# Second feed-forward: forming the combined weight blocks on the Vector engine instead of GpSimd

A Trainium2 kernel in raw Bass, reviewed for correctness before it was run.

## The reference

~~~python
import math
import jax
import jax.numpy as jnp
from jax import lax
import numpy as np
D_MODEL = 1024
BATCH = 1
SEQ = 512
DEPTH = 2
DEC_BATCH = 1
DEC_SEQ = 256
PAST_LEN = 128
GRID_W = 64
HEAD_DIM = 64
D_MIX = D_MODEL
A_HEADS = 4
A_DIM = A_HEADS * HEAD_DIM
A_LORA_W = 32
A_LORA_A = 32
A_LORA_G = 64
B_HEADS = 8
B_DIM = B_HEADS * HEAD_DIM
NA_KH_MAX = 8
NA_KW = 16
C_DIM = D_MIX - A_DIM - B_DIM
C_GROUPS = C_DIM // HEAD_DIM
HY_ORDER = 2
HY_BANDS = 16
HY_EMB = 1 + 2 * HY_BANDS
HY_FF = 64
HY_FAST_DECAY_PCT = 0.3
HY_SLOW_DECAY_PCT = 1.5
HY_TARGET = 1e-2
D_FF = 2816
NORM_EPS = 1e-5
GN_EPS = 64e-5
A_COLS = 3 * A_DIM + 2 * A_LORA_W + 2 * A_LORA_A + A_LORA_G
B_COLS = 3 * B_DIM
C_COLS = (HY_ORDER + 1) * C_DIM
N_PROJ = A_COLS + B_COLS + C_COLS
kernel_name = 'hybrid_bidir_rwkv7_natten2d_hyena_encoder'
def rms_norm(x, g):
    xf = x.astype(jnp.float32)
    y = xf * lax.rsqrt(jnp.mean(xf * xf, axis=-1, keepdims=True) + NORM_EPS)
    return (y * g.astype(jnp.float32)).astype(x.dtype)
def group_rms_norm(x, g, n_groups):
    xf = x.astype(jnp.float32)
    xg = xf.reshape(xf.shape[:-1] + (n_groups, xf.shape[-1] // n_groups))
    y = xg * lax.rsqrt(jnp.mean(xg * xg, axis=-1, keepdims=True) + NORM_EPS)
    return y.reshape(xf.shape) * g.astype(jnp.float32)
def swiglu(x, w_in, w_out):
    gate, up = jnp.split(x @ w_in, 2, axis=-1)
    return (jax.nn.silu(gate) * up) @ w_out
def shift_prev(x):
    return jnp.pad(x, ((0, 0), (1, 0), (0, 0)))[:, :-1]
def shift_next(x):
    return jnp.pad(x, ((0, 0), (0, 1), (0, 0)))[:, 1:]
def wkv7_scan(r, decay, k, v, kk, a, reverse):
    bsz, _, n_h, n = r.shape
    def step(s, inp):
        r_t, w_t, k_t, v_t, kk_t, a_t = inp
        s = (s * w_t[:, :, None, :]
             - jnp.einsum('bhij,bhj->bhi', s, kk_t)[..., None] * (kk_t * a_t)[:, :, None, :]
             + v_t[..., None] * k_t[:, :, None, :])
        return s, jnp.einsum('bhij,bhj->bhi', s, r_t)
    xs = tuple(jnp.swapaxes(t, 0, 1) for t in (r, decay, k, v, kk, a))
    s0 = jnp.zeros((bsz, n_h, n, n), jnp.float32)
    _, o = lax.scan(step, s0, xs, reverse=reverse)
    return jnp.swapaxes(o, 0, 1)
def rwkv7_direction(r, decay, k, v, kk, a, r_k, ln_g, ln_b, reverse):
    o = wkv7_scan(r, decay, k, v, kk, a, reverse)
    mu = jnp.mean(o, axis=-1, keepdims=True)
    var = jnp.mean(jnp.square(o - mu), axis=-1, keepdims=True)
    o = (o - mu) * lax.rsqrt(var + GN_EPS) * ln_g + ln_b
    return o + jnp.sum(r * k * r_k, axis=-1, keepdims=True) * v
def rwkv7_mixer(p, lp):
    bsz, t_len, _ = p.shape
    p = p.astype(jnp.float32)
    p = p + lp['rwkv_mu'] * (0.5 * (shift_prev(p) + shift_next(p)) - p)
    cuts = [A_DIM, 2 * A_DIM, 3 * A_DIM, 3 * A_DIM + 2 * A_LORA_W,
            3 * A_DIM + 2 * A_LORA_W + 2 * A_LORA_A]
    r, k, v, wd, ad, gd = jnp.split(p, cuts, axis=-1)
    wd = wd.reshape(bsz, t_len, 2, A_LORA_W)
    ad = ad.reshape(bsz, t_len, 2, A_LORA_A)
    w_log = -jax.nn.softplus(-(lp['rwkv_w0'] + jnp.einsum('btdr,drc->btdc', jnp.tanh(wd), lp['rwkv_w_up']))) - 0.5
    decay = jnp.exp(-jnp.exp(w_log))
    a = jax.nn.sigmoid(lp['rwkv_a0'] + jnp.einsum('btdr,drc->btdc', ad, lp['rwkv_a_up']))
    g = jax.nn.sigmoid(gd) @ lp['rwkv_g_up']
    def heads(t):
        return t.reshape(t.shape[:-1] + (A_HEADS, HEAD_DIM))
    kk = heads(k * lp['rwkv_k_k'])
    kk = kk / jnp.maximum(jnp.sqrt(jnp.sum(kk * kk, axis=-1, keepdims=True)), 1e-12)
    k_dir = heads(k[:, :, None, :] * (1.0 + (a - 1.0) * lp['rwkv_k_a']))
    decay, a = heads(decay), heads(a)
    r, v = heads(r), heads(v)
    ln_g = lp['rwkv_ln_g'].reshape(A_HEADS, HEAD_DIM)
    ln_b = lp['rwkv_ln_b'].reshape(A_HEADS, HEAD_DIM)
    y_fwd = rwkv7_direction(r, decay[:, :, 0], k_dir[:, :, 0], v, kk, a[:, :, 0],
                            lp['rwkv_r_k'], ln_g, ln_b, False)
    y_bwd = rwkv7_direction(r, decay[:, :, 1], k_dir[:, :, 1], v, kk, a[:, :, 1],
                            lp['rwkv_r_k'], ln_g, ln_b, True)
    return (y_fwd + y_bwd).reshape(bsz, t_len, A_DIM) * g
def neighbourhood_attention(p, rpb):
    bsz, t_len, _ = p.shape
    rows = t_len // GRID_W
    kh = min(NA_KH_MAX, rows)
    q, k, v = jnp.split(p, 3, axis=-1)
    def grid(t):
        return t.reshape(bsz, rows, GRID_W, B_HEADS, HEAD_DIM)
    q = grid(q) * (HEAD_DIM ** -0.5)
    k, v = grid(k), grid(v)
    col = jnp.arange(GRID_W)
    col_start = jnp.clip(col - NA_KW // 2, 0, GRID_W - NA_KW)
    col_ok = (col[None, :] >= col_start[:, None]) & (col[None, :] < col_start[:, None] + NA_KW)
    dx_idx = jnp.clip(col[None, :] - col[:, None] + NA_KW - 1, 0, 2 * NA_KW - 2)
    def row_block(r):
        rs = jnp.clip(r - kh // 2, 0, rows - kh)
        kb = lax.dynamic_slice_in_dim(k, rs, kh, axis=1)
        vb = lax.dynamic_slice_in_dim(v, rs, kh, axis=1)
        qr = lax.dynamic_index_in_dim(q, r, axis=1, keepdims=False)
        dy_idx = rs + jnp.arange(kh) - r + NA_KH_MAX - 1
        bias = rpb[:, dy_idx[None, :, None], dx_idx[:, None, :]].astype(jnp.float32)
        s = jnp.einsum('bqhd,bkwhd->bhqkw', qr, kb).astype(jnp.float32) + bias
        s = jnp.where(col_ok[:, None, :], s, -jnp.inf)
        pr = jax.nn.softmax(s.reshape(bsz, B_HEADS, GRID_W, kh * GRID_W), axis=-1)
        pr = pr.reshape(s.shape).astype(vb.dtype)
        return jnp.einsum('bhqkw,bkwhd->bqhd', pr, vb)
    o = lax.map(row_block, jnp.arange(rows))
    return jnp.moveaxis(o, 0, 1).reshape(bsz, t_len, B_DIM)
def hyena_filters(seq_len, lp):
    f32 = jnp.float32
    t = jnp.linspace(0.0, 1.0, seq_len, dtype=f32)[:, None]
    w = 2.0 * math.pi * jnp.arange(seq_len, dtype=f32)[:, None] / seq_len
    f = jnp.linspace(1e-4, HY_BANDS - 1, HY_BANDS, dtype=f32)[None, :]
    z = jnp.concatenate([t, jnp.cos(f * w), -jnp.sin(f * w)], axis=-1)
    freq = lp['hy_sin_freq'].astype(f32)
    h = jnp.sin(freq * (z @ lp['hy_ff_w1'].astype(f32) + lp['hy_ff_b1'].astype(f32)))
    h = jnp.sin(freq * (h @ lp['hy_ff_w2'].astype(f32) + lp['hy_ff_b2'].astype(f32)))
    h = (h @ lp['hy_ff_w3'].astype(f32)).reshape(seq_len, 2, HY_ORDER, C_DIM)
    max_decay = math.log(HY_TARGET) / HY_FAST_DECAY_PCT
    min_decay = math.log(HY_TARGET) / HY_SLOW_DECAY_PCT
    deltas = jnp.linspace(min_decay, max_decay, C_DIM, dtype=f32)
    h = h * jnp.exp(-t * jnp.abs(deltas))[:, None, None, :]
    h_fwd, h_bwd = h[:, 0], h[:, 1]
    kern = jnp.concatenate([h_fwd, jnp.zeros((1, HY_ORDER, C_DIM), f32), jnp.flip(h_bwd[1:], axis=0)], axis=0)
    return kern / jnp.sum(jnp.abs(kern), axis=0, keepdims=True)
def fft_long_conv(u, kern_fft, seq_len):
    u_fft = jnp.fft.rfft(u, n=2 * seq_len, axis=1)
    return jnp.fft.irfft(u_fft * kern_fft[None], n=2 * seq_len, axis=1)[:, :seq_len]
def hyena_mixer(p, lp):
    seq_len = p.shape[1]
    cw = lp['hy_conv_w']
    p = shift_prev(p) * cw[0] + p * cw[1] + shift_next(p) * cw[2] + lp['hy_conv_b']
    v, x1, x2 = jnp.split(p.astype(jnp.float32), HY_ORDER + 1, axis=-1)
    kern_fft = jnp.fft.rfft(hyena_filters(seq_len, lp), axis=0)
    d_skip = lp['hy_bias'].astype(jnp.float32)
    z = x1 * (fft_long_conv(v, kern_fft[:, 0], seq_len) + v * d_skip[0])
    return x2 * (fft_long_conv(z, kern_fft[:, 1], seq_len) + z * d_skip[1])
def encoder_layer(x, lp):
    x = x + 0.5 * swiglu(rms_norm(x, lp['norm_ffn1']), lp['ffn1_w_in'], lp['ffn1_w_out'])
    h = rms_norm(x, lp['norm_mix'])
    proj = h @ lp['w_in']
    pa, pb, pc = jnp.split(proj, [A_COLS, A_COLS + B_COLS], axis=-1)
    ya = rwkv7_mixer(pa, lp)
    yb = group_rms_norm(neighbourhood_attention(pb, lp['na_rpb']), lp['na_out_norm'], B_HEADS)
    yc = group_rms_norm(hyena_mixer(pc, lp), lp['hy_out_norm'], C_GROUPS)
    mixed = jnp.concatenate([ya, yb, yc], axis=-1).astype(x.dtype)
    x = x + mixed @ lp['w_out']
    x = x + 0.5 * swiglu(rms_norm(x, lp['norm_ffn2']), lp['ffn2_w_in'], lp['ffn2_w_out'])
    return x
def encoder_trunk(x, params, final_norm):
    for layer in range(DEPTH):
        lp = {name: arr[layer] for name, arr in params.items()}
        x = encoder_layer(x, lp)
    return rms_norm(x, final_norm)
def setup_inputs(seed: int = 0) -> dict:
    key = jax.random.key(seed)
    ks = iter(jax.random.split(key, 40))
    f32 = jnp.float32
    L = DEPTH
    def normal(shape, scale):
        return jax.random.normal(next(ks), shape, f32) * scale
    def uniform(shape, lo, hi):
        return jax.random.uniform(next(ks), shape, f32, lo, hi)
    def gain(shape):
        return 1.0 + 0.05 * jax.random.normal(next(ks), shape, f32)
    return {
        'x_prompt': normal((BATCH, SEQ, D_MODEL), 1.0),
        'x_sample': normal((DEC_BATCH, DEC_SEQ, D_MODEL), 1.0),
        'norm_ffn1': gain((L, D_MODEL)),
        'ffn1_w_in': normal((L, D_MODEL, 2 * D_FF), D_MODEL ** -0.5),
        'ffn1_w_out': normal((L, D_FF, D_MODEL), D_FF ** -0.5),
        'norm_mix': gain((L, D_MODEL)),
        'w_in': normal((L, D_MODEL, N_PROJ), D_MODEL ** -0.5),
        'rwkv_mu': uniform((L, A_COLS), 0.0, 1.0),
        'rwkv_w0': uniform((L, 2, A_DIM), -5.0, -0.5),
        'rwkv_w_up': normal((L, 2, A_LORA_W, A_DIM), 0.5 * A_LORA_W ** -0.5),
        'rwkv_a0': normal((L, 2, A_DIM), 0.5),
        'rwkv_a_up': normal((L, 2, A_LORA_A, A_DIM), 0.5 * A_LORA_A ** -0.5),
        'rwkv_g_up': normal((L, A_LORA_G, A_DIM), A_LORA_G ** -0.5),
        'rwkv_k_k': 0.85 + normal((L, A_DIM), 0.05),
        'rwkv_k_a': 1.0 + normal((L, A_DIM), 0.05),
        'rwkv_r_k': normal((L, A_HEADS, HEAD_DIM), 0.1),
        'rwkv_ln_g': gain((L, A_DIM)),
        'rwkv_ln_b': normal((L, A_DIM), 0.02),
        'na_rpb': normal((L, B_HEADS, 2 * NA_KH_MAX - 1, 2 * NA_KW - 1), 0.1),
        'na_out_norm': gain((L, B_DIM)),
        'hy_conv_w': normal((L, 3, C_COLS), 3 ** -0.5),
        'hy_conv_b': normal((L, C_COLS), 0.02),
        'hy_ff_w1': normal((L, HY_EMB, HY_FF), HY_EMB ** -0.5),
        'hy_ff_b1': normal((L, HY_FF), 0.5),
        'hy_ff_w2': normal((L, HY_FF, HY_FF), HY_FF ** -0.5),
        'hy_ff_b2': normal((L, HY_FF), 0.5),
        'hy_ff_w3': normal((L, HY_FF, 2 * HY_ORDER * C_DIM), HY_FF ** -0.5),
        'hy_sin_freq': gain((L, HY_FF)),
        'hy_bias': normal((L, HY_ORDER, C_DIM), 0.1),
        'hy_out_norm': gain((L, C_DIM)),
        'w_out': normal((L, D_MIX, D_MODEL), D_MIX ** -0.5),
        'norm_ffn2': gain((L, D_MODEL)),
        'ffn2_w_in': normal((L, D_MODEL, 2 * D_FF), D_MODEL ** -0.5),
        'ffn2_w_out': normal((L, D_FF, D_MODEL), D_FF ** -0.5),
        'final_norm': gain((D_MODEL,)),
    }
def reference(x_prompt, x_sample, norm_ffn1, ffn1_w_in, ffn1_w_out, norm_mix, w_in,
              rwkv_mu, rwkv_w0, rwkv_w_up, rwkv_a0, rwkv_a_up, rwkv_g_up, rwkv_k_k, rwkv_k_a,
              rwkv_r_k, rwkv_ln_g, rwkv_ln_b, na_rpb, na_out_norm, hy_conv_w, hy_conv_b,
              hy_ff_w1, hy_ff_b1, hy_ff_w2, hy_ff_b2, hy_ff_w3, hy_sin_freq, hy_bias, hy_out_norm,
              w_out, norm_ffn2, ffn2_w_in, ffn2_w_out, final_norm):
    params = {
        'norm_ffn1': norm_ffn1, 'ffn1_w_in': ffn1_w_in, 'ffn1_w_out': ffn1_w_out,
        'norm_mix': norm_mix, 'w_in': w_in,
        'rwkv_mu': rwkv_mu, 'rwkv_w0': rwkv_w0, 'rwkv_w_up': rwkv_w_up, 'rwkv_a0': rwkv_a0,
        'rwkv_a_up': rwkv_a_up, 'rwkv_g_up': rwkv_g_up, 'rwkv_k_k': rwkv_k_k, 'rwkv_k_a': rwkv_k_a,
        'rwkv_r_k': rwkv_r_k, 'rwkv_ln_g': rwkv_ln_g, 'rwkv_ln_b': rwkv_ln_b,
        'na_rpb': na_rpb, 'na_out_norm': na_out_norm,
        'hy_conv_w': hy_conv_w, 'hy_conv_b': hy_conv_b, 'hy_ff_w1': hy_ff_w1, 'hy_ff_b1': hy_ff_b1,
        'hy_ff_w2': hy_ff_w2, 'hy_ff_b2': hy_ff_b2, 'hy_ff_w3': hy_ff_w3, 'hy_sin_freq': hy_sin_freq,
        'hy_bias': hy_bias, 'hy_out_norm': hy_out_norm,
        'w_out': w_out, 'norm_ffn2': norm_ffn2, 'ffn2_w_in': ffn2_w_in, 'ffn2_w_out': ffn2_w_out,
    }
    y_prompt = encoder_trunk(x_prompt, params, final_norm)
    y_sample = encoder_trunk(x_sample, params, final_norm)
    return (y_prompt, y_sample)
_drawn_inputs = setup_inputs
def setup_inputs(seed=0):
    import zlib
    import numpy as np
    out = dict(_drawn_inputs(seed))
    spreads = {}
    factors = {'rwkv_w_up': 4.124,
     'rwkv_k_k': 3.459,
     'rwkv_ln_g': 2.741,
     'rwkv_ln_b': 3.666,
     'hy_out_norm': 2.742,
     'norm_ffn2': 3.052}
    for name, (base, spread) in spreads.items():
        noise = np.random.default_rng([zlib.crc32(name.encode()), seed]).standard_normal(out[name].shape)
        drawn = base * np.exp(spread * noise) if base else spread * noise
        out[name] = jnp.asarray(drawn.astype(out[name].dtype))
    for name, factor in factors.items():
        out[name] = (out[name] * factor).astype(out[name].dtype)
    return out
~~~

## The kernel before

This version passed the check below.

Parts that the change does not touch are left out, as marked.

~~~python
from contextlib import ExitStack
import numpy as np
import concourse.bass as bass
from concourse import mybir
F32 = mybir.dt.float32
F32R = mybir.dt.float32r
BF16 = mybir.dt.bfloat16
ACT = mybir.ActivationFunctionType
ALU = mybir.AluOpType
AX = mybir.AxisListType
P = 128
LAYERS = 2
D = 1024
KT = D // P
SEQ, DEC = 512, 256
T = SEQ + DEC
SEGS = [(0, SEQ), (SEQ, DEC)]
HALF = T // 2
FF = 2816
FT = FF // P
HD = 64
GRID = 64
A_DIM, B_DIM, C_DIM = 256, 512, 256
A_TILES, C_TILES, QK_TILES, V_TILES = 8, 6, 8, 4
PROJ_TILES = A_TILES + C_TILES + QK_TILES + V_TILES
OUT_TILES = D // P
FF_BLOCKS = [[(0, 6), (6, 6), (12, 5), (17, 5)], [(0, 5), (5, 5), (10, 4), (14, 4), (18, 4)]]
FF_MOST = [max(n for _, n in b) for b in FF_BLOCKS]
FF_OUTS = [2 * OUT_TILES * len(b) for b in FF_BLOCKS]
FF_USES = [2 * FT + len(b) * OUT_TILES for b in FF_BLOCKS]
RAWS, SPLITS = 3, 4
UNITS = 7
HALVES = 2 * SPLITS
KH = KT // 2
M_ORDER = (0, 4, 1, 5, 2, 6, 3, 7)
USES = FF_USES[0] + PROJ_TILES + OUT_TILES + FF_USES[1]
UNIT_BASE, OUT_SLOT = [], []
# ... lines 38 to 42 left out
CH = 64
CHUNKS = T // CH
HB = CHUNKS // 2
GROUPS = CHUNKS // 4
TILES = ((0, 0), (1, 1), (0, 1), (1, 0))
NORM_EPS, GN_EPS = 1e-5, 64e-5
DECAY_SCALE = -float(np.exp(-0.5))
TWO_PI_HI = 6.28125
TWO_PI_LO = float(2 * np.pi - 6.28125)
MAGIC = float(1.5 * 2 ** 23)
PI = 3.1415925
NEG = -1e30
PAIRS, QUADS = 4, 12
KEYS = 256
KEY_BASE = [0, 64, 192, 256, 512, 512]
V_OF = [(0, 1), (4, 5), (5, 6), (2, 3)]
V_COLUMN = [0, 16, 32, 48, 8, 24, 40]
TAIL_ITEMS = [("chain", s) for s in range(2, 8)] + [(n, i, f) for n in ("read", "mean", "var") for i in range(2) for f in range(2)]
TAIL_DONE = len(TAIL_ITEMS) // 2
TURN_ORDER = (4, 5, 0, 1, 2, 3)
INVERSE_ORDER = (4, 5, 0, 1, 2, 3)
EARLY_SPECTRA = ((0, 0), (1, 0))
K_ORDER = (0, 2, 3, 1, 4, 5, 6, 7)
EARLY_UNITS = 4
QUAD_OF = [(hp, 4) for hp in range(PAIRS)] + [(hp, g) for hp in range(PAIRS) for g in (0, 2)]
PCOLS = [("norm_ffn1", 8), ("norm_mix", 8), ("norm_ffn2", 8), ("rwkv_mu", 8), ("rwkv_w0", 4), ("rwkv_a0", 4),
# ... lines 69 to 71 left out
POFF = {}
NPAR = 0
# ... lines 74 to 76 left out
SCOLS = [("lora", 256), ("g_up", 256)]
SOFF = {}
NSMALL = 0
# ... lines 80 to 82 left out
CCOLS = [("ident", 128), ("ones", 128), ("blk", 128), ("masks", 512), ("eye", 64)]
COFF = {}
NCONST = 0
# ... lines 86 to 88 left out
LOW_D, LOW_O, UP_D, UP_O, LOW_S, UP_S, LOW_I, UP_I = range(8)
HCOLS = [("forward", 2560), ("inverse", 2560), ("decay", 1536), ("z", 768)]
HWOFF = {"w1": 0, "w2": 64, "w3": 128, "skip": 128}
NHW = 1152
SKIP_ROW = 64
FOLDS = [(0, (0, 1), (2, 3)), (0, (0, 1), (2, 3)), (1, (4,), (5,))]
FOLD_ORDER = (2, 0, 1)
TAP_TILES = [(0, 1, 2, 3), (4, 5)]
SEG_FOLDS = [(0, 1), (2,)]
TAP_GROUPS = [(0, 0), (1, 0), (0, 1), (1, 1)]
KERNEL_STORES = [(o, a) for o, s in TAP_GROUPS for a in SEG_FOLDS[s]]
FILTER_AT = {2: ("mlp", 1), 5: ("mlp", 2), 7: ("taps", 0, 0, 0), 8: ("taps", 0, 0, 2), 9: ("sum", 0, 0),
# ... lines 101 to 103 left out
FILTER_LAST_IN = [("nrm", 0, 0), ("kern", 1, 1), ("kern", 0, 2), ("kern", 1, 2)]
# ... lines 105 to 107 left out
HOFF = {}
NHY = 0
# ... lines 110 to 122 left out
def build(nc, xT, wa, par_d, small_d, const_d, hy_d, hw_d, bias_d, outT):
    v_rows = nc.dram_tensor("v_rows", (LAYERS, T, B_DIM), F32).ap()
    cqk = nc.dram_tensor("conv_q_k", (LAYERS, C_TILES + QK_TILES, P, T), F32).ap()
    kern_d = nc.dram_tensor("kern_rows", (LAYERS, 2, 3, P, 1024), F32).ap()
    with ExitStack() as ctx:
        def sem(name):
            return ctx.enter_context(nc.semaphore(name))
        ctx.enter_context(nc.sbuf_tensor("fence", [P, 212000], mybir.dt.uint8))
# ... lines 131 to 138 left out
        LIMIT = 229368
        TILE = 4 * T
# ... lines 141 to 151 left out
        Z = fix.at
        Z_SPLIT = Z + 2 * KT * TILE
        Z_MIXED = Z_SPLIT + 2 * SPLITS * 4 * KT * P
        Z_AFTER = Z_MIXED + OUT_TILES * TILE
# ... lines 156 to 227 left out
        STAGES = 3
# ... lines 229 to 240 left out
        NR = rb("NR", [P, CHUNKS, 3, CH])
        Q = rb("Q", [P, CHUNKS, 2, CH])
        M2X = rb("M2X", [P, CHUNKS, 2, CH])
        sq_a = rb("sq_a", [P, CHUNKS, CH])
        DEAD = rb.at
        LATE = DEAD
# ... lines 247 to 252 left out
        ALPHA, RHO, EYE, BETA = range(4)
# ... lines 254 to 256 left out
        SCB, BIASES = 3, 3
# ... lines 258 to 276 left out
        KERN_AT = [(8192, 12288, 26624), (0, 4096, 16384)]
# ... lines 278 to 283 left out
        ps = ctx.enter_context(nc.psum_tensor("ps", [P, 8, 512], F32))
# ... lines 285 to 315 left out
        L = range(LAYERS)
        DI = [(d, i) for d in range(2) for i in range(2)]
        BATCH = 11
        LORA_AT = {0: 0, 1: 1, 2: 2, 3: 3}
        PREPARE_AT = {(4, 1): "decay", (5, 0): "scan", (5, 1): "cum", (5, 2): "rate", (6, 0): "key", (6, 1): "ksum", (6, 2): "keys",
                      (7, 0): "alpha", (7, 2): "feat_ab", (8, 0): "rho", (8, 2): "feat"}
        CHAIN_AT = {0: 2, 1: 3, 2: 4, 3: 5, 4: 6, 6: 7}
        TAIL_AT = {(2, 8): ("read", 0, 0), (2, 9): ("read", 0, 1), (3, 0): ("mean", 0, 0), (3, 1): ("mean", 0, 1),
                   (3, 2): ("var", 0, 0), (3, 3): ("var", 0, 1), (3, 4): ("bonus", 0), (3, 5): ("bonus", 1),
                   (3, 6): ("gate", 0), (3, 8): ("gate", 1)}
        def layer_keys(fn):
            return [(l,) + k for l in L for k in fn()]
# ... lines 328 to 343 left out
        ACT_STAGES = (3, 4, 5, 7, 8, 10)
        VECTOR_STAGES = (0, 1, 2, 3, 4, 5, 6, 7, 9, 10)
        def k_ra():
# ... lines 347 to 349 left out
            for q in range(4):
                for s in range(BATCH):
# ... lines 352 to 364 left out
                    if q == 3 and s in (6, 8):
                        out += [("gate", (s - 6) // 2)]
            out += [("osq", 1, 0), ("osq", 1, 1), ("oln", 1, 0, 0), ("oln", 1, 0, 1), ("oroot", 1, 0)]
            return out + [("oln", 1, 1, 0), ("oln", 1, 1, 1), ("oroot", 1, 1)]
# ... lines 369 to 531 left out
        def whole(n):
            return n - 2 * FT * (n // USES) - sum(in_pair(USES * (n // USES) + u) for u in range(USES - FF_USES[1], n % USES))
        def slot_of(n):
            l, t = n // USES, ffn_of(n)
# ... lines 536 to 543 left out
        def tile_used(n):
            l, t = n // USES, ffn_of(n)
            if t is not None:
                if t[2] == "in":
                    return s_gu, l * 2 * FT + 2 * t[3] + 2
                return s_fo, x_count(l, t[0]) + 16 * t[1] + 2 * t[3] + 2
            u = n % USES - FF_USES[0]
# ... lines 551 to 558 left out
        def slot_free(n):
            l, t = n // USES, ffn_of(n)
            if t is not None and t[0] == 1 and t[3] < 4:
                j0, nj = FF_BLOCKS[1][t[1]]
                last = max(u for u in range(UNITS * nj) if (UNIT_BASE[t[1]] + u) % HALVES // 2 == slot_of(n))
                return s_prod, UNITS * (FT * l + j0) + last + 1
            return tile_used(n - SPLITS)
        def unit_place(j, i):
            b = [n for n, (j0, nj) in enumerate(FF_BLOCKS[1]) if j0 <= j < j0 + nj][0]
            u = UNITS * (j - FF_BLOCKS[1][b][0]) + i
            return b, u, (UNIT_BASE[b] + u) % HALVES
        def unit_tile(w, j, i):
            half = unit_place(j, i)[2]
            return w[:, half // 2, KH * (half % 2):KH * (half % 2) + KH, :]
        def unit_free(l, j, i):
            b, u, _ = unit_place(j, i)
            if u >= HALVES:
                return s_prod, UNITS * (FT * l + j) + i - HALVES + 1
            return s_fo, (x_count(l, 1) + 16 * (b - 1) if b else x_count(l, 2)) + 2 * (4 + u // 2) + 2
        def pair_use(l, j):
            b = unit_place(j, 0)[0]
            return use_base(l, 3) + 2 * j + OUT_TILES * b
        SUM_AT = {1: 0, 2: 0, 4: 1, 5: 0}
        SUM_DONE = {1: 1, 4: 2, 2: 3, 5: 4}
        def unit_raw(l, j, i):
            if i in SUM_AT:
                return wsum[:, SUM_AT[i], :, :]
            n = pair_use(l, j) + (i == 6)
            k = 0 if i == 0 else KH
            return wring[:, n % RAWS, k:k + KH, :]
        def pair_part(i, n):
            for n0, n1, tiles in parts[i]:
                if n0 <= n < n1:
                    return tiles + (n - n0,)
        def released(n):
            if in_pair(n):
                l = n // USES
                j, side = ffn_of(n)[3:]
                return s_ulo, UNITS * (FT * l + j) + (7 if side else 5)
            return s_w, whole(n) + 1
        block = ctx.enter_context(nc.Block())
        @block.sync
        def _(sp):
            def load_tile(n):
                if n >= RAWS:
                    sp.wait_ge(*released(n - RAWS))
                k = tile_k(n) * P
                sp.dma_start(wring[:, n % RAWS, :, :].rearrange("p k m -> p (k m)")[:, 0:k],
                             wa[n // USES, n % USES][:, 0:k]).then_inc(s_wa[n % RAWS], 16)
            def load_params(l):
                sp.dma_start(par[:, :], par_d[l]).then_inc(s_par, 16)
# ... lines 610 to 619 left out
            for l in L:
# ... lines 621 to 626 left out
                for n in range(C_TILES + QK_TILES):
# ... lines 628 to 632 left out
                    load_tile(USES * l + FF_USES[0] + A_TILES + 5 + n)
                for u in range(FF_USES[0] + A_TILES + 5 + C_TILES + QK_TILES, FF_USES[0] + PROJ_TILES + RAWS):
                    load_tile(USES * l + u)
                for tt in range(6):
# ... lines 637 to 680 left out
                for i, done in enumerate([("dft", 1, FOLD_ORDER[-1]), ("inv", 1, 1)]):
                    sp.wait_ge(*hp.at(l, *done))
                    sp.dma_start(x[:, 4 * i:4 * i + 4, :], outT[:, 4 * i:4 * i + 4, :]).then_inc(s_back[i], 16)
                for u in range(FF_USES[0] + PROJ_TILES + RAWS, USES):
                    if l + 1 < LAYERS and u == USES - FF_USES[1] // 2:
                        sp.wait_ge(s_g, 20 * (l + 1))
                        load_params(l + 1)
                    load_tile(USES * l + u)
            for c in range(KT):
                sp.wait_ge(s_fin, c + 1)
                sp.dma_start(outT[:, c, :], hout[:, c, :]).then_inc(s_out, 16)
            sp.wait_ge(s_out, 16 * KT)
        @block.gpsimd
        def _(pool):
            def load_decay(s):
                g = TAP_TILES[s]
                pool.dma_start(dec[:, 0:len(g), :].rearrange("p g c -> p (g c)"),
                               hy_d[:, HOFF["decay"] + 256 * g[0]:HOFF["decay"] + 256 * g[0] + 256 * len(g)]).then_inc(s_dec, 16)
            def load_table(a):
                n, i0 = (4, 4 * a) if a < 2 else (2, 8)
                forward_d = hy_d[:, HOFF["forward"]:HOFF["forward"] + 2560].rearrange("p (t i c) -> p t i c", t=2, c=P)
                pool.dma_start(tables[a % 2][:, :, 0:n, :], forward_d[:, :, i0:i0 + n, :]).then_inc(s_tab[a % 2], 16)
            def filter_taps(l, n):
                o, s = TAP_GROUPS[n]
                for p in TAP_TILES[s]:
                    pool.wait_ge(*fa.at(l, "abs", o, p))
                    if p == TAP_TILES[s][0]:
                        if n:
                            po, ps_ = TAP_GROUPS[n - 1]
                            pool.wait_ge(*fv.at(l, "scaled", po, SEG_FOLDS[ps_][-1]))
                        m = pool.tensor_copy(acc[:, :], taps[:, p % 2, :])
                    else:
                        pool.wait_ge(*fg.at(l, "acc", o, p - 1))
                        m = pool.tensor_tensor(acc[:, :], acc[:, :], taps[:, p % 2, :], ALU.add)
                    m.then_inc(*fg.inc(l, "acc", o, p))
                if s == 0:
                    pool.wait_ge(*fg.at(l, "acc", o, 3))
                    load_table(1)
            def store_kernel(l, n):
                o, s = TAP_GROUPS[n]
                for a in SEG_FOLDS[s]:
                    pool.wait_ge(*fv.at(l, "scaled", o, a))
                    pool.dma_start(kern_d[l, o, a], kst[:, :, :].rearrange("p k c -> p (k c)")).then_inc(s_kst, 16)
            def weight_sums(l, j):
                J, n = FT * l + j, pair_use(l, j)
                for t in (n, n + 1):
                    pool.wait_ge(s_wa[t % RAWS], 16 * (t // RAWS + 1))
                g1, g2 = [wring[:, n % RAWS, k:k + KH, :] for k in (0, KH)]
                u1, u2 = [wring[:, (n + 1) % RAWS, k:k + KH, :] for k in (0, KH)]
                if J:
                    pool.wait_ge(s_ulo, UNITS * (J - 1) + 6)
                pool.tensor_tensor(wsum[:, 0, :, :], u1, u2, ALU.add).then_inc(s_wsum, 1)
                pool.tensor_tensor(wsum[:, 1, :, :], g1, u1, ALU.subtract).then_inc(s_wsum, 1)
                pool.wait_ge(s_ulo, UNITS * J + 2)
                pool.tensor_tensor(wsum[:, 0, :, :], wsum[:, 0, :, :], g1, ALU.subtract).then_inc(s_wsum, 1)
                pool.wait_ge(s_wsum, 4 * J + 3)
                pool.wait_ge(s_ulo, UNITS * J + 3)
                pool.tensor_tensor(wsum[:, 0, :, :], g2, wsum[:, 0, :, :], ALU.subtract).then_inc(s_wsum, 1)
            for l in L:
                pool.wait_ge(s_gu, 2 * l * FT + 1)
                pool.dma_start(w12[0:64, :], hw_d[l, 0:64, 0:HWOFF["w3"]]).then_inc(s_hz, 16)
                pool.dma_start(hwt[0:SKIP_ROW + 1, :], hw_d[l, 0:SKIP_ROW + 1, HWOFF["w3"]:NHW]).then_inc(s_hz, 16)
                pool.dma_start(hz[0:33, :], hy_d[0:33, HOFF["z"]:HOFF["z"] + T]).then_inc(s_hz, 16)
                load_decay(0)
                load_table(0)
                for n in range(len(TAP_GROUPS)):
                    filter_taps(l, n)
                    store_kernel(l, n)
                    if n == 1:
                        pool.wait_ge(*fv.at(l, "eo", 1, 3))
                        load_decay(1)
                        pool.wait_ge(*fp.at(l, "kern", 1, 0))
                        load_table(2)
                pool.wait_ge(s_const, 16)
                pool.wait_ge(s_spill, 16 * (l + 1))
                pool.wait_ge(s_h, 8 * (2 * l + 2))
                pool.wait_ge(s_sq, 8 * (3 * l + 2))
                for t in feat:
                    m = pool.tensor_copy(t[:, :, EYE, :], eye_b(CHUNKS))
                m.then_inc(s_clear, 1)
                for j in range(FT):
                    weight_sums(l, j)
        @block.tensor
        def _(pe):
            pe_last = [None]
            norms = [0]
            gns = [0]
            def mm(out, lhsT, rhs, start=True, stop=True):
                return pe.matmul(out, lhsT, rhs, start=start, stop=stop)
            def mm3(out, lhs, rhs, start, stop):
                mm(out, lhs[0], rhs[0], start, False)
                mm(out, lhs[0], rhs[1], False, False)
                return mm(out, lhs[1], rhs[0], False, stop)
            def norm():
                pe.wait_ge(s_const, 16)
                pe.wait_ge(s_acc, 7 * (norms[0] + 1))
                for f in range(2):
                    mm(bank(6 + f, HALF), cs("ones"), rstd[:, f * HALF:(f + 1) * HALF]).then_inc(s_sum, 1)
                norms[0] += 1
            def tile_in(n):
                pe.wait_ge(s_w, whole(n) + 1)
                return wh[:, slot_of(n), :, :], wl[:, slot_of(n), :, :]
            def w_k(w, c):
                return w[0][:, c, :], w[1][:, c, :]
            def h_k(c, cols):
                return hh[:, c, cols], hl[:, c, cols]
            def filters(l, unit, block):
                job = FILTER_AT.get(unit)
                if job is None:
                    return
                if block:
                    pe.wait_ge(s_xup, x_count(l, 0) + 16 * block)
                if job[0] == "mlp":
                    n = job[1]
                    if n == 1:
                        pe.wait_ge(s_hz, 48 * (l + 1))
                    else:
                        pe.wait_ge(*fa.at(l, "sin", 1))
                    for s, (t0, tn) in enumerate(SEGS):
                        if n == 1:
                            m = mm(ps[0:64, 4 + s, 0:tn], w12[0:33, 0:64], hz[0:33, t0:t0 + tn])
# ... lines 802 to 849 left out
            def ffn(l):
                n = use_base(l, 0)
                u0 = l * 2 * FT
                hbase = KT * hmade[0]
                hmade[0] += 1
# ... lines 855 to 895 left out
            def product(l, j, i):
                J = FT * l + j
                b = 3 * (j % 2) + (0, 2, 0, 1, 0, 2, 0)[i]
                pe.wait_ge(s_ulo, UNITS * J + i + 1)
                high, low = unit_tile(wh, j, i), unit_tile(wl, j, i)
                for k in range(KH):
                    if j == 0:
                        pe.wait_ge(s_g, 20 * l + 5 * k + (1, 2, 3, 4, 5, 4, 5)[i])
                    gh, gl, _, at = pair_part(k, i)
                    m = mm3_onto(bank(b, HALF), (high[:, k, :], low[:, k, :]), (gh[:, at, :], gl[:, at, :]),
                            k == 0 and i in (0, 1, 3), k == KH - 1, i in (2, 4, 5, 6))
                m.then_inc(s_prod, 1)
            def ffn_pairs(l):
                n = use_base(l, 3)
                for b, (j0, nj) in enumerate(FF_BLOCKS[1]):
                    for j in range(j0, j0 + nj):
                        J = FT * l + j
# ... lines 913 to 934 left out
                    for m_ in range(OUT_TILES):
                        w = tile_in(n)
                        n += 1
                        for hf_ in (1, 0):
# ... lines 939 to 944 left out
                            for k in range(nj):
                                if m_ == 0:
                                    pe.wait_ge(s_act1, 2 * (FT * l + j0 + k) + 2 - hf_)
                                m = mm3(bank(4 + v % 4, HALF), w_k(w, k), (ah1[:, k, cols], al1[:, k, cols]),
                                        k == 0, k == nj - 1)
# ... lines 950 to 1098 left out
            def between(l, q, s):
# ... lines 1100 to 1127 left out
                if q == 3 and s in (6, 8):
# ... lines 1129 to 1131 left out
                    else:
                        pe.wait_ge(*ra_.at(l, "gate", 0))
                    lo = SOFF["g_up"] + P * i
                    for f, (t0, tn) in enumerate(SEGS):
                        m = mm(bank(6 + f, tn), small[0:64, lo:lo + P], pa[0:64, 7, t0:t0 + tn])
                    m.then_inc(*rp.inc(l, "gate", i))
            def prepare(l, i):
                pe.wait_ge(*rv.at(l, "ksq", i))
# ... lines 1140 to 1396 left out
        def _(sa):
            A = sa.activation
# ... lines 1399 to 1413 left out
            def split_to(n):
                while split[0] <= min(n, LAYERS * USES - 1):
                    t = split[0]
                    sa.wait_ge(s_wa[t % RAWS], 16 * (t // RAWS + 1))
                    if t >= SPLITS:
                        sa.wait_ge(*slot_free(t))
                    k = tile_k(t)
                    sa.copy(wh[:, slot_of(t), 0:k, :], wring[:, t % RAWS, 0:k, :]).then_inc(s_whi, 1)
                    split[0] += 1
            def square(m, ready, tile=None):
# ... lines 1424 to 1480 left out
            def unit_high(l, j, i):
                if i in SUM_AT:
                    sa.wait_ge(s_wsum, 4 * (FT * l + j) + SUM_DONE[i])
                else:
                    n = pair_use(l, j) + (i == 6)
                    sa.wait_ge(s_wa[n % RAWS], 16 * (n // RAWS + 1))
                sa.wait_ge(*unit_free(l, j, i))
                sa.copy(unit_tile(wh, j, i), unit_raw(l, j, i)).then_inc(s_uhi, 1)
            def hold(l, j, i):
                J = FT * l + j
                sa.wait_ge(s_prod, UNITS * J + i + 1)
                if J:
                    sa.wait_ge(s_exit, 4 * (J - 1) + (1, 2, 3)[i])
                sa.copy(held[i][:, :], bank(3 * (j % 2) + (0, 2, 0)[i], HALF)).then_inc(s_held, 1)
            def act_high1(l, j, t):
                b, _, _ = unit_place(j, 0)
                j0 = FF_BLOCKS[1][b][0]
                sa.wait_ge(s_mul1, 2 * (FT * l + j) + 2 - t)
                if b and j == j0 and t:
                    sa.wait_ge(s_fo, x_count(l, 1) + 16 * b)
                sa.copy(ah1[:, j - j0, t * HALF:(t + 1) * HALF], gated1[:, t, :]).then_inc(s_ahi1, 1)
            def silu_of(l, j, t):
                sa.wait_ge(s_exit, 4 * (FT * l + j) + (3 if t else 1))
                A(silu1[:, t, :], silu1[:, t, :], ACT.Silu).then_inc(s_sil1, 1)
            def ffn_pairs(l):
# ... lines 1506 to 1562 left out
            def pair_second(l, i, ready):
                sa.wait_ge(s_xup, ready)
                gh, _, _, at = pair_part(i, 3)
                A(gh[:, at:at + 3:2, :], x[:, KH + i, :].rearrange("p (a t) -> p a t", a=2), ACT.Copy,
                  scale=prm("norm_ffn2", KH + i)).then_inc(s_ghi, 1)
                for n, made in ((2, 2), (4, 3), (6, 4)):
                    gh, _, ts, at = pair_part(i, n)
                    sa.wait_ge(s_t, 4 * (4 * l + i) + made)
                    sa.copy(gh[:, at, :], ts[:, at, :]).then_inc(s_ghi, 1)
                square(2 * i + 1, 0, KH + i)
            def pair_done(l, p):
                ready = x_count(l, 2) + 2 * p + 2
# ... lines 1575 to 1642 left out
            def rwkv(l):
                for q in range(4):
                    for s in range(BATCH):
# ... lines 1646 to 1656 left out
                        if q == 3 and s in (6, 8):
                            i = (s - 6) // 2
                            sa.wait_ge(*rp.at(l, "gate", i))
                            for f, (t0, tn) in enumerate(SEGS):
                                m = sa.copy(pa[:, i, t0:t0 + tn], bank(6 + f, tn))
                            m.then_inc(*ra_.inc(l, "gate", i))
            def gn(tile):
                n = gns[0]
# ... lines 1665 to 1814 left out
        def _(ve):
# ... lines 1816 to 1818 left out
            TT, TS, STT = ve.tensor_tensor, ve.tensor_scalar, ve.scalar_tensor_tensor
            M, AD, SU = ALU.mult, ALU.add, ALU.subtract
# ... lines 1821 to 1828 left out
            def split_to(n):
                while split[0] <= min(n, LAYERS * USES - 1):
                    t = split[0]
                    ve.wait_ge(s_whi, whole(t) + 1)
                    k = tile_k(t)
                    TT(wl[:, slot_of(t), 0:k, :], wring[:, t % RAWS, 0:k, :], wh[:, slot_of(t), 0:k, :].bitcast(F32), SU)\
                        .then_inc(s_w, 1)
                    split[0] += 1
# ... lines 1837 to 1843 left out
            def low_h(gain, c):
                n = KT * hmade[0] + c
                ve.wait_ge(s_hhi, n + 1)
                STT(hl[:, c, :], x[:, c, :], prm(gain, c), hh[:, c, :].bitcast(F32), M, SU).then_inc(s_h, 1)
                if c == KT - 1:
                    hmade[0] += 1
# ... lines 1850 to 1873 left out
            def filters(l, unit):
# ... lines 1875 to 1891 left out
                if job and job[0] == "taps":
# ... lines 1893 to 1895 left out
                    for p in (p0, p0 + 1):
# ... lines 1897 to 1911 left out
                        TT(se[:, p - g0, :], tf, tb, AD)
                        TT(so[:, p - g0, :], tf, tb, SU).then_inc(*fv.inc(l, "eo", o, p))
                if job and job[0] == "sum":
                    _, o, s = job
# ... lines 1916 to 1920 left out
                if job and job[0] == "kern":
                    _, o, a = job
                    k = KERNEL_STORES.index((o, a))
                    ve.wait_ge(*fa.at(l, "odd", o, a))
                    ve.wait_ge(*fv.at(l, "nrm", o, FOLDS[a][0]))
                    if 6 * l + k:
                        ve.wait_ge(s_kst, 16 * (6 * l + k))
                    TT(kst[:, 0:2, :].rearrange("p t c -> p (t c)"), bank(4), kodd[:, :], AD)
                    TT(kst[:, 2:4, :].rearrange("p t c -> p (t c)"), bank(4), kodd[:, :], SU).then_inc(*fv.inc(l, "kern", o, a))
                    ve.wait_ge(*fv.at(l, "kern", o, a))
                    TT(kst[:, :, :], kst[:, :, :], nrm[:, :].unsqueeze(1).broadcast_to([P, 4, 256]), M)\
                        .then_inc(*fv.inc(l, "scaled", o, a))
            def ffn(l, cap):
                n = use_base(l, 0)
                for b, (j0, nj) in enumerate(FF_BLOCKS[0]):
                    for j in range(j0, j0 + nj):
                        split_to(min(n + 3, cap))
                        n += 2
                        for hf_ in range(2):
                            u = l * 2 * FT + 2 * j + hf_
                            cols = slice(hf_ * HALF, (hf_ + 1) * HALF)
                            ve.wait_ge(s_gu, u + 1)
                            if u >= 2:
                                ve.wait_ge(s_act, u - 1)
                            TT(silu[:, u % 2, :], bank(2 * (u % 2), HALF), rstd[:, cols], M).then_inc(s_gate, 1)
                            TT(gated[:, u % 2, :], bank(2 * (u % 2) + 1, HALF), rstd[:, cols], M).then_inc(s_up, 1)
                            ve.wait_ge(s_silu, u + 1)
                            ve.wait_ge(s_up, u + 1)
                            TT(gated[:, u % 2, :], silu[:, u % 2, :], gated[:, u % 2, :], M).then_inc(s_mul, 1)
                            ve.wait_ge(s_ahi, u + 1)
                            TT(al_[:, j - j0, cols], gated[:, u % 2, :], ah[:, j - j0, cols].bitcast(F32), SU)\
                                .then_inc(s_act, 1)
                            filters(l, 2 * j + hf_)
                    last = b == len(FF_BLOCKS[0]) - 1
                    for m in range(OUT_TILES):
                        split_to(min(n + 2, cap))
                        n += 1
                        for hf_ in range(2):
                            add_out(l, 0, 16 * b + 2 * m + hf_, 0.5, 4)
                        if last and m:
                            x_done("norm_mix", m - 1)
                x_done("norm_mix", OUT_TILES - 1)
            def unit_low(l, j, i):
                J = FT * l + j
                ve.wait_ge(s_uhi, UNITS * J + i + 1)
                if i == 4:
                    ve.wait_ge(s_wsum, 4 * J + 4)
                TT(unit_tile(wl, j, i), unit_raw(l, j, i), unit_tile(wh, j, i).bitcast(F32), SU).then_inc(s_ulo, 1)
            def first_gate(l, j):
                J, b = FT * l + j, 3 * (j % 2) + 1
                ve.wait_ge(s_prod, UNITS * J + 4)
                ve.wait_ge(s_held, 3 * J + 1)
                step(TT(bank(b, HALF), bank(b, HALF), held[0][:, :], AD))
                TT(silu1[:, 0, :], bank(b, HALF), rstd[:, 0:HALF], M).then_inc(s_exit, 1)
            def second_up(l, j):
                J, b = FT * l + j, 3 * (j % 2)
                ve.wait_ge(s_prod, UNITS * J + 5)
                ve.wait_ge(s_held, 3 * J + 2)
                TT(gated1[:, 1, :], bank(b, HALF), held[1][:, :], AD).then_inc(s_exit, 1)
                ve.wait_ge(s_exit, 4 * J + 2)
                TT(gated1[:, 1, :], gated1[:, 1, :], rstd[:, HALF:T], M)
            def second_gate(l, j):
                J, b = FT * l + j, 3 * (j % 2) + 2
                ve.wait_ge(s_prod, UNITS * J + 6)
                ve.wait_ge(s_held, 3 * J + 3)
                step(TT(bank(b, HALF), bank(b, HALF), held[2][:, :], AD))
                TT(silu1[:, 1, :], bank(b, HALF), rstd[:, HALF:T], M).then_inc(s_exit, 1)
            def first_up(l, j):
                J, b = FT * l + j, 3 * (j % 2)
                ve.wait_ge(s_prod, UNITS * J + 7)
                step_on(TT(gated1[:, 0, :], bank(b, HALF), rstd[:, 0:HALF], M), s_exit, 4 * J + 4)
            def gate_up(l, j, t):
                J = FT * l + j
                ve.wait_ge(s_sil1, 2 * J + t + 1)
                TT(gated1[:, t, :], silu1[:, t, :], gated1[:, t, :], M).then_inc(s_mul1, 1)
            def act_low1(l, j, t):
                J, j0 = FT * l + j, FF_BLOCKS[1][unit_place(j, 0)[0]][0]
                cols = slice(t * HALF, (t + 1) * HALF)
                ve.wait_ge(s_ahi1, 2 * J + 2 - t)
                TT(al1[:, j - j0, cols], gated1[:, t, :], ah1[:, j - j0, cols].bitcast(F32), SU).then_inc(s_act1, 1)
            def ffn_pairs(l):
                n = use_base(l, 3)
                after = "norm_ffn1" if l + 1 < LAYERS else None
                for b, (j0, nj) in enumerate(FF_BLOCKS[1]):
                    n += 2 * nj
                    split[0] = n
                    last = b == len(FF_BLOCKS[1]) - 1
                    cap = LAYERS * USES - 1 if last else n + OUT_TILES - 1
# ... lines 2009 to 2055 left out
            def pair_first(l, i):
                _, gl, ts, at = pair_part(i, 1)
                gain, g0 = prm("norm_ffn2", i), 4 * l + i
                ve.wait_ge(s_y, g0 + 1)
                STT(ts[:, at, :], x[:, i, HALF:T], gain, y1[:, :], M, SU).then_inc(s_t, 1)
                gh, gl0, _, at0 = pair_part(i, 0)
                ve.wait_ge(s_ghi, 6 * g0 + 1)
                STT(gl0[:, at0, :], x[:, i, 0:HALF], gain, gh[:, at0, :].bitcast(F32), M, SU).then_inc(s_g, 1)
                add_squares(2 * i)
            def pair_second(l, i):
                gain, g0 = prm("norm_ffn2", KH + i), 4 * l + i
                _, _, t1, a1 = pair_part(i, 1)
                _, _, t2, a2 = pair_part(i, 2)
                _, _, t3, a3 = pair_part(i, 4)
                _, _, t4, a4 = pair_part(i, 6)
                ve.wait_ge(s_t, 4 * g0 + 1)
                STT(t2[:, a2, :], x[:, KH + i, HALF:T], gain, t1[:, a1, :], M, SU).then_inc(s_t, 1)
                ve.wait_ge(s_t, 4 * g0 + 2)
                TT(t3[:, a3, :], t2[:, a2, :], y1[:, :], SU).then_inc(s_t, 1)
                STT(t4[:, a4, :], x[:, KH + i, 0:HALF], gain, t2[:, a2, :], M, SU).then_inc(s_t, 1)
                def low(n, highs):
                    gh, gl, ts, at = pair_part(i, n)
                    ve.wait_ge(s_ghi, 6 * g0 + highs)
                    return TT(gl[:, at, :], ts[:, at, :], gh[:, at, :].bitcast(F32), SU)
                low(1, 2).then_inc(s_g, 1)
                ve.wait_ge(s_t, 4 * g0 + 4)
                low(2, 4).then_inc(s_g, 1)
                gh, gl, _, at = pair_part(i, 3)
                STT(gl[:, at:at + 3:2, :], x[:, KH + i, :].rearrange("p (a t) -> p a t", a=2), gain,
                    gh[:, at:at + 3:2, :].bitcast(F32), M, SU).then_inc(s_g, 1)
                low(4, 5)
                low(6, 6).then_inc(s_g, 1)
# ... lines 2088 to 2141 left out
            def batch(l, q, s, g):
# ... lines 2143 to 2146 left out
                X = M2X[:, h, 1, :]
# ... lines 2148 to 2187 left out
            def prepare(l, q, part):
# ... lines 2189 to 2198 left out
                elif part == "cum":
                    TT(tmp[:, 0, :], tmp[:, 2, :], tmp[:, 0, :], SU).then_inc(*rv.inc(l, "cum", q))
                elif part == "rate":
                    step(TS(kf, tmp[:, 1, :], prm("rwkv_k_a", i), dpar[:, 16 + i:17 + i], M, AD))
# ... lines 2203 to 2270 left out
            def ocen(l, d, i, *banks):
                ve.wait_ge(*rp.at(l, "mean", d, i))
                ve.wait_ge(*rv.at(l, "oread", d, i))
                for f in range(2):
                    m = TT(half_cols(olocal[d], i, f), half_cols(olocal[d], i, f), units(banks[f]), SU)
                m.then_inc(*rv.inc(l, "ocen", d, i))
            def onorm(l, d, i):
# ... lines 2278 to 2321 left out
            def tail_item(l, n):
# ... lines 2323 to 2332 left out
                if kind == "mean":
                    ve.wait_ge(*rp.at(l, "mean", 1, i, f))
                    ve.wait_ge(*rv.at(l, "oread", 1, i, f))
                    TT(o, o, units(7), SU).then_inc(*rv.inc(l, "ocen", 1, i, f))
            def tail_end(l, i):
                ve.wait_ge(*rv.at(l, "onorm", 1, i))
                step(STT(mixed[:, i, :], flat(olocal[1][:, i, :, :]), prm("rwkv_ln_g", i), mixed[:, i, :], M, AD))
                ve.wait_ge(*ra_.at(l, "gate", i))
                TT(mixed[:, i, :], mixed[:, i, :], pa[:, i, :], M).then_inc(*rv.inc(l, "done", i))
            def gn(tile, gain, c):
# ... lines 2343 to 2349 left out
            def hyena(l):
                ve.wait_ge(s_kl, 96 * (l + 1))
                for o in range(2):
                    for j, a in enumerate(FOLD_ORDER):
                        b = 2 * (j % 2)
                        ve.wait_ge(*ha.at(l, "odd", o, a))
                        TT(xab[:, 0, :], bank(b), odd[:, j % 2, :], AD)
                        TT(xab[:, 1, :], bank(b), odd[:, j % 2, :], SU).then_inc(*hv.inc(l, "take", o, a))
                        if o and j == 2:
                            split_to(use_base(l, 2))
# ... lines 2360 to 2375 left out
                        TT(sums[:, a, 0, :], yab[:, 0, :], yab[:, 1, :], AD)
                        TT(sums[:, a, 1, :], yab[:, 0, :], yab[:, 1, :], SU).then_inc(*hq.inc(l, "sums", o, a))
                    if o == 0:
                        tail_end(l, 0)
# ... lines 2380 to 2401 left out
            def low_mixed(l, place):
                k = K_ORDER[place]
                ve.wait_ge(s_mhi, 8 * l + place + 1)
                TT(ml[:, k, :], mixed[:, k, :], mh[:, k, :].bitcast(F32), SU).then_inc(s_m, 1)
            def attention(l):
                def smooth(k):
# ... lines 2408 to 2623 left out
def kernel(**inputs):
# ... lines 2625 to 2628 left out
    args = [nc.dram_tensor(n, v.shape, mybir.dt.from_np(v.dtype), kind="ExternalInput").ap() for n, v in arrays.items()]
    args.append(nc.dram_tensor("outT", (P, KT, T), F32, kind="ExternalOutput").ap())
# ... lines 2631 to 2635 left out
~~~

## The change

The seven-product scheme of the second feed-forward needs four sums and differences of gate and up weight blocks for each column tile `j`. This version takes that work off the GpSimd queue and issues it from the Vector queue, woven into `unit_low`. The first two sums are made before unit 0 is split, and the other two right after units 1 and 2. The `s_wsum` counts are kept, so the Scalar engine's `unit_high` waits stay as they were.

~~~diff
--- before.py
+++ after.py
@@ -720,23 +720,8 @@
                 o, s = TAP_GROUPS[n]
                 for a in SEG_FOLDS[s]:
                     pool.wait_ge(*fv.at(l, "scaled", o, a))
                     pool.dma_start(kern_d[l, o, a], kst[:, :, :].rearrange("p k c -> p (k c)")).then_inc(s_kst, 16)
-            def weight_sums(l, j):
-                J, n = FT * l + j, pair_use(l, j)
-                for t in (n, n + 1):
-                    pool.wait_ge(s_wa[t % RAWS], 16 * (t // RAWS + 1))
-                g1, g2 = [wring[:, n % RAWS, k:k + KH, :] for k in (0, KH)]
-                u1, u2 = [wring[:, (n + 1) % RAWS, k:k + KH, :] for k in (0, KH)]
-                if J:
-                    pool.wait_ge(s_ulo, UNITS * (J - 1) + 6)
-                pool.tensor_tensor(wsum[:, 0, :, :], u1, u2, ALU.add).then_inc(s_wsum, 1)
-                pool.tensor_tensor(wsum[:, 1, :, :], g1, u1, ALU.subtract).then_inc(s_wsum, 1)
-                pool.wait_ge(s_ulo, UNITS * J + 2)
-                pool.tensor_tensor(wsum[:, 0, :, :], wsum[:, 0, :, :], g1, ALU.subtract).then_inc(s_wsum, 1)
-                pool.wait_ge(s_wsum, 4 * J + 3)
-                pool.wait_ge(s_ulo, UNITS * J + 3)
-                pool.tensor_tensor(wsum[:, 0, :, :], g2, wsum[:, 0, :, :], ALU.subtract).then_inc(s_wsum, 1)
             for l in L:
                 pool.wait_ge(s_gu, 2 * l * FT + 1)
                 pool.dma_start(w12[0:64, :], hw_d[l, 0:64, 0:HWOFF["w3"]]).then_inc(s_hz, 16)
                 pool.dma_start(hwt[0:SKIP_ROW + 1, :], hw_d[l, 0:SKIP_ROW + 1, HWOFF["w3"]:NHW]).then_inc(s_hz, 16)
@@ -757,10 +742,8 @@
                 pool.wait_ge(s_sq, 8 * (3 * l + 2))
                 for t in feat:
                     m = pool.tensor_copy(t[:, :, EYE, :], eye_b(CHUNKS))
                 m.then_inc(s_clear, 1)
-                for j in range(FT):
-                    weight_sums(l, j)
         @block.tensor
         def _(pe):
             pe_last = [None]
             norms = [0]
@@ -1959,14 +1942,33 @@
                             add_out(l, 0, 16 * b + 2 * m + hf_, 0.5, 4)
                         if last and m:
                             x_done("norm_mix", m - 1)
                 x_done("norm_mix", OUT_TILES - 1)
+            def weight_sums(l, j):
+                J, n = FT * l + j, pair_use(l, j)
+                for t in (n, n + 1):
+                    ve.wait_ge(s_wa[t % RAWS], 16 * (t // RAWS + 1))
+                g1, u1, u2 = wring[:, n % RAWS, 0:KH, :], wring[:, (n + 1) % RAWS, 0:KH, :], wring[:, (n + 1) % RAWS, KH:KT, :]
+                if J:
+                    ve.wait_ge(s_ulo, UNITS * (J - 1) + 6)
+                TT(wsum[:, 0, :, :], u1, u2, AD).then_inc(s_wsum, 1)
+                TT(wsum[:, 1, :, :], g1, u1, SU).then_inc(s_wsum, 1)
+            def next_sum(l, j, k):
+                J, n = FT * l + j, pair_use(l, j)
+                gate = wring[:, n % RAWS, KH * k:KH * k + KH, :]
+                ve.wait_ge(s_wsum, 4 * J + (1, 3)[k])
+                ve.wait_ge(s_ulo, UNITS * J + 2 + k)
+                TT(wsum[:, 0, :, :], *((gate, wsum[:, 0, :, :]) if k else (wsum[:, 0, :, :], gate)), SU).then_inc(s_wsum, 1)
             def unit_low(l, j, i):
                 J = FT * l + j
+                if i == 0:
+                    weight_sums(l, j)
                 ve.wait_ge(s_uhi, UNITS * J + i + 1)
                 if i == 4:
                     ve.wait_ge(s_wsum, 4 * J + 4)
                 TT(unit_tile(wl, j, i), unit_raw(l, j, i), unit_tile(wh, j, i).bitcast(F32), SU).then_inc(s_ulo, 1)
+                if i in (1, 2):
+                    next_sum(l, j, i - 1)
             def first_gate(l, j):
                 J, b = FT * l + j, 3 * (j % 2) + 1
                 ve.wait_ge(s_prod, UNITS * J + 4)
                 ve.wait_ge(s_held, 3 * J + 1)
~~~

## The check

The check is the build for the chip, then a run in the instruction-level simulator with its race detector on. The run must end, and the outputs must be finite and agree with the reference within bounds. The ways it can end:

A. it passes
B. a data race: two accesses to the same memory (SBUF, PSUM or DRAM) that nothing orders, a PSUM bank conflict among them
C. a semaphore race: a wait that different increments can meet, or an increment or clear that is not ordered with a wait and can change what the wait sees
D. deadlock or hang: instructions wait on each other for ever, whether the build finds the cycle, the simulator stops, or the run times out
E. NaN or inf turns up in an output or on the way
F. wrong values: finite, but they differ from the reference by more than the check allows
G. a read of memory that was never written or still holds another tile's data, or an access out of bounds
H. the build refuses the kernel: no space, an operand or instruction that the hardware rules do not allow, or a check of the builder such as low-precision accumulation
I. the chip stops the program with an error

## The review, before the run

**Arithmetic.** The old sequence was u1+u2, g1−u1, wsum0−g1, g2−wsum0. The new `weight_sums` makes the first two. `next_sum(…, 0)` makes wsum0−g1 and `next_sum(…, 1)` makes g2−wsum0, because `gate` is `KH * k:KH * k + KH` of the gate tile and the operand order flips with `k`. The values, fp32 type and shapes are unchanged. Safe.

**Counts on `s_wsum`.** Each `j` gives two increments at unit 0, one after unit 1 and one after unit 2, so four in all. The order is still sum 0, sum 1, next 0, next 1. `SUM_DONE = {1: 1, 4: 2, 2: 3, 5: 4}` therefore names the same events. All increments come from one engine, in order.

**`wsum[:, 0]`.**
- Read after write: `next_sum` waits for `4 * J + (1, 3)[k]`. Order from a wait or an explicit drain matters here, because the Trainium skill's VectorE page says same-engine order alone does not make a read-after-write safe.
- `unit_low` 1, 2 and 5 wait on `s_uhi`. The Scalar copy behind it waited for 4J+1, 4J+3 or 4J+4.
- Overwrite after the Scalar read: `unit_low(1)` waits for `s_uhi` 7J+2 before `next_sum(0)`, and unit 2 does the same with 7J+3.
- Reuse in the next `j`: `s_ulo` ≥ 7(J−1)+6 covers unit 5, and its `s_uhi` wait covers the Scalar reader.

**`wsum[:, 1]`.** It is written at 4J+2. Scalar unit 4 waits for that count, and Vector unit 4 waits for 4J+4. The next write follows unit 5 of the previous `j`. Safe.

**`wring`.** Both tiles are awaited through `s_wa`. The gate tile is released at `s_ulo` 7J+5. Its last sum read is next 1, and the kept wait `if i == 4: ve.wait_ge(s_wsum, 4 * J + 4)` puts that before the release. The up tile is released at 7J+7, after sums 0 and 1. Safe.

**New waits inside the Vector queue.** Unit 0 now also needs tile n+1.
- In steady state, its load needs `released(n-2)`, the previous gate tile at 7(J−1)+5. That is an earlier Vector instruction, so there is no self-wait.
- At a block start, n−2 is output tile 6. The visible output loop uses `split_to(min(n + 2, cap))`, which splits tile 6 at m=4. `unit_free` lets unit 0 start only after output tile 4 is consumed. If the omitted loops use the same lead, the load is reachable.

**GpSimd in layer 1.** It no longer passes through the layer-0 sums before reloading filter tables. `s_gu` ≥ 45 means the Tensor engine has reached the layer-1 feed-forward. That is after every layer-0 product, each of which waited on `s_ulo`. The ordering survives.

**First use of `wsum` in a layer.** Any alias with earlier buffers was ordered by the tile loads and GpSimd's prefix waits. Vector is behind the same loads and its own earlier work. This looks at least as strong, though the addresses are not shown.

**Least trusted place.** Scalar `unit_high(j, 1)` waits for 4J+1. GpSimd could supply that while Vector was busy elsewhere. Now Vector must first reach `unit_low(j, 0)`.

A cycle needs a Vector operation before `unit_low(j, 0)` that waits on a Scalar operation queued after `unit_high(j, 1)`. An example is Scalar running highs 0 and 1, then a SiLU or `pair_second` copy, while Vector consumes that copy before lows 0 and 1.

The old code already tied high 2 to low 1 and high 5 to low 2, so any such Scalar operation must sit between highs 1 and 2. In steady state the Vector operation must also lie between `unit_low(j-1, 5)` and `unit_low(j, 0)`, because sum 0 already waited for the former. That window is narrow. The early units, woven into the output projection, leave a wider one. The queue orders there are not shown, so this cannot be closed completely.

**Operands.** Both inputs start at partition 0 in SBUF, so the differing-quadrant hang does not apply. No PSUM is touched and nothing unwritten is read.

A 0.67, B 0.03, C 0.01, D 0.24, E 0.01, F 0.02, G 0.01, H 0.01, I 0.00

Forecast: A

## The result

The version passed the check. It also gave the right result on a Trainium2 chip.

## An earlier try

An earlier version of this change failed with a data race:

~~~text
RaceCondition: Single-core race (core 0)
WRITE(wsum_83) without proper synchronization with prior op READ(wsum_83) which is DVE instruction #1428, but this WRITE is only synchronized with DVE instructions through #1427.
Prior Instruction I-32002 : DVE TensorTensor wait:S[unit_high_ready]>=41 out=[dt.float32r@wl_63_set+2560:[[4096, 128], [1, 512]]] in=[dt.float32@wsum_83_set:[[1024, 128], [1, 512]], dt.float32@wh_62_set+2560:[[4096, 128], [1, 512]]] op=AluOpType.subtract  update:S[unit_split_ready]++1
Current Instruction I-32013 : DVE TensorTensor wait:S[w_tile_loaded2]>=704 out=[dt.float32@wsum_83_set:[[1024, 128], [1, 512]]] in=[dt.float32@wring_50_set+2048:[[3072, 128], [1, 512]], dt.float32@wring_50_set+2560:[[3072, 128], [1, 512]]] op=AluOpType.add  update:S[weight_sums_made]++1
~~~

From that version to this one:

~~~diff
--- before.py
+++ after.py
@@ -1942,24 +1942,27 @@
                             add_out(l, 0, 16 * b + 2 * m + hf_, 0.5, 4)
                         if last and m:
                             x_done("norm_mix", m - 1)
                 x_done("norm_mix", OUT_TILES - 1)
             def weight_sums(l, j):
                 J, n = FT * l + j, pair_use(l, j)
                 for t in (n, n + 1):
                     ve.wait_ge(s_wa[t % RAWS], 16 * (t // RAWS + 1))
                 g1, u1, u2 = wring[:, n % RAWS, 0:KH, :], wring[:, (n + 1) % RAWS, 0:KH, :], wring[:, (n + 1) % RAWS, KH:KT, :]
+                if J:
+                    ve.wait_ge(s_ulo, UNITS * (J - 1) + 6)
                 TT(wsum[:, 0, :, :], u1, u2, AD).then_inc(s_wsum, 1)
                 TT(wsum[:, 1, :, :], g1, u1, SU).then_inc(s_wsum, 1)
             def next_sum(l, j, k):
                 J, n = FT * l + j, pair_use(l, j)
                 gate = wring[:, n % RAWS, KH * k:KH * k + KH, :]
                 ve.wait_ge(s_wsum, 4 * J + (1, 3)[k])
+                ve.wait_ge(s_ulo, UNITS * J + 2 + k)
                 TT(wsum[:, 0, :, :], *((gate, wsum[:, 0, :, :]) if k else (wsum[:, 0, :, :], gate)), SU).then_inc(s_wsum, 1)
             def unit_low(l, j, i):
                 J = FT * l + j
                 if i == 0:
                     weight_sums(l, j)
                 ve.wait_ge(s_uhi, UNITS * J + i + 1)
                 if i == 4:
                     ve.wait_ge(s_wsum, 4 * J + 4)
                 TT(unit_tile(wl, j, i), unit_raw(l, j, i), unit_tile(wh, j, i).bitcast(F32), SU).then_inc(s_ulo, 1)
~~~

## Which parts matter

Each of these was run through the same check:

- the change without its part at lines 724 to 738 (from `def weight_sums(l, j):`) of the kernel before: passed the check

## Why

The move puts the writer of `wsum` in the same queue as one of its readers. A wait that once ordered two engines now orders two Vector instructions. The earlier try shows one case where a wait on `s_ulo` is still needed there.

**`wsum[:, 0]`, reuse in the next `j`.** The failed try lacked `if J: ve.wait_ge(s_ulo, UNITS * (J - 1) + 6)`. The reported read waits for `S[unit_high_ready]>=41`. `unit_low` waits for `UNITS * J + i + 1`, and 41 = 7·5 + 5 + 1, so the read is unit 5 of J = 5.

The reported write waits for `S[w_tile_loaded2]>=704`, which is 16·44, so its tile is 43·3 + 2 = 131. For layer 0, `pair_use` of j = 6 is 76 + 26 + 8 + 12 + 8 = 130. Tile 131 is therefore its up tile, and the write is the first sum of J = 6.

The missing wait for J = 6 is `s_ulo` ≥ 7·5 + 6 = 41, the value that unit 5 of J = 5 brings about.

The wait on the tile alone reaches one unit less far. Tile 131 reuses the slot of tile 128, the gate tile of j = 5. Its release is `UNITS * (FT * l + j) + (7 if side else 5)`, that is 40, the count after unit 4. This fits the tool's "only synchronized with DVE instructions through #1427", with the read at #1428. That #1427 is unit 4 is an inference.

**`wsum[:, 0]`, in-place updates within one `j`.** `unit_low` 1 reads slot 0, and `next_sum(l, j, 0)` then overwrites it. `ve.wait_ge(s_wsum, 4 * J + (1, 3)[k])` orders the sum that slot 0 held, but does not reach the Vector read after that sum. `ve.wait_ge(s_ulo, UNITS * J + 2 + k)` orders the Vector read: unit 1 makes 7J+2, and unit 2 makes 7J+3.

Each wait is met by the `unit_low` issued just before. One count more would have stopped the queue: `next_sum(…, 0)` would stand ahead of `unit_low(j, 2)`, which alone brings 7J+3.

The Scalar reader is covered too. `unit_low` waits for `s_uhi`, which the copy of the same unit raises.

**`wsum[:, 1]`.** Unit 4 is its only user. The wait for 7(J−1)+6 includes unit 4's 7(J−1)+5, and unit 4's `s_uhi` wait covers the Scalar copy.

**Gate tile in `wring`.** It is released at 7J+5, when unit 4 is done. Unit 4 first waits for `s_wsum` 4J+4, the sum that last reads the tile. In the version before, with the sum on GpSimd, the release would not have proved without that wait that the sum had finished reading. Whether the wait is still needed with the sum earlier in the same queue was not run.

**Counts.** Four increments per `j` come from one queue in the old order, so `SUM_DONE` still names the same events.

**Queue order.** Sum 0 now stands before `unit_low(j, 0)` in the Vector queue, so unit 1 of the Scalar engine depends on how far Vector has got. The order of the early units is in lines left out. The passing run shows that no cycle closes there.

**The removed GpSimd definition.** The run that kept lines 724 to 738 passed. With the call loop gone, nothing calls that function, so its removal has no effect.

**Not settled.** The last step added two waits at once, and neither was tried alone (not run). The report shows the need for the first; it does not show that the one in `next_sum` would be missed. Nor does it show why J = 6 was the trip reported, since trips 1 to 5 use the same code. Running both sets of sums on two engines was not run.

## On a chip

This version gave the right result on a Trainium2 chip, so for this input the simulator's pass was borne out. Whether the chip would return wrong data without the added `s_ulo` waits is open: the skill's VectorE page measures a stale read after a write on that engine, but it shows no measurement of a write after a read.

## The review in hindsight

The forecast was right. The step that decided it was "Reuse in the next `j`: `s_ulo` ≥ 7(J−1)+6 covers unit 5". That is the place where the earlier try raced, and the wait there is one of the two which that try lacked.

There is one real gap. For the in-place updates the review closed "Overwrite after the Scalar read" and the read after write on `s_wsum`, but not the overwrite after Vector's own read in `unit_low` 1 and 2. The `s_uhi` wait it cites covers only the Scalar copy. The line that closes the Vector read, `ve.wait_ge(s_ulo, UNITS * J + 2 + k)`, was in the change and is not named in the review.

The 0.24 for D rested on queue orders in lines left out, and the review said so. The run ended, so no such cycle closed.

## What to carry to other kernels

When work moves to the engine that already reads its buffer, keep the semaphore waits that ordered the two engines. The race detector asked for one between a Vector read and a later Vector write of the same bytes. Work out how far each remaining wait reaches: here a tile's release came at 40, and the last read of the sum at 41. A wait on the engine's own counter must be met by an instruction that stands earlier in the same queue.
